# A change to a kernel

A Trainium2 kernel in raw Bass. Each change is traced through the code before it is run; then its result is given, and at the end why.

## The inputs

From the reference program:

~~~python
D_MODEL = 1024
BATCH = 1
SEQ = 256
DEPTH = 1
DEC_BATCH = 8
DEC_SEQ = 1
PAST_LEN = 2048
PAGE_SIZE = 128
N_MIXERS = 2
SSD_EXPAND = 2
SSD_INNER = SSD_EXPAND * D_MODEL
SSD_HEAD_DIM = 64
SSD_HEADS = SSD_INNER // SSD_HEAD_DIM
SSD_GROUPS = 8
SSD_HPG = SSD_HEADS // SSD_GROUPS
SSD_STATE = 128
SSD_CONV = 4
SSD_CHUNK = 128
SSD_GN = SSD_GROUPS * SSD_STATE
SSD_CONV_DIM = SSD_INNER + 2 * SSD_GN
SSD_IN_DIM = SSD_INNER + SSD_CONV_DIM + SSD_HEADS
SC_WIDTH = 3
N_EXPERTS = 32
TOP_K = 4
D_EXPERT = D_MODEL
SWIGLU_LIMIT = 7.0
SWIGLU_ALPHA = 1.702
EPS = 1e-5
kernel_name = 'hybrid_ssd_shortconv_moe_adaln_step'
~~~

The reference program's inputs, by name, type and shape:

~~~text
x_prompt: float32 [1, 256, 1024]
x_sample: float32 [8, 1, 1024]
c_prompt: float32 [1, 1024]
c_sample: float32 [8, 1024]
state_ssm: float32 [8, 32, 64, 128]
state_ssm_conv: float32 [8, 3, 4096]
state_sconv: float32 [8, 2, 1024]
ada_w: float32 [1, 1024, 6144]
ada_b: float32 [1, 6144]
norm1_w: float32 [1, 1024]
norm2_w: float32 [1, 1024]
ssd_w_in: float32 [1024, 6176]
ssd_conv_w: float32 [4, 4096]
ssd_conv_b: float32 [4096]
ssd_dt_bias: float32 [32]
ssd_A_log: float32 [32]
ssd_D: float32 [32]
ssd_norm_w: float32 [2048]
ssd_w_out: float32 [2048, 1024]
sc_w_in: float32 [1024, 3072]
sc_conv_w: float32 [3, 1024]
sc_w_out: float32 [1024, 1024]
router_w: float32 [1, 1024, 32]
router_b: float32 [1, 32]
moe_w_gate_up: float32 [1, 32, 1024, 2048]
moe_b_gate_up: float32 [1, 32, 2048]
moe_w_down: float32 [1, 32, 1024, 1024]
moe_b_down: float32 [1, 32, 1024]
final_norm_w: float32 [1024]
~~~

## The kernel

This version passes the check below. Parts that the changes do not touch are left out, as marked.

~~~python
from contextlib import ExitStack
import concourse.bass as bass
from concourse import mybir
F32 = mybir.dt.float32
I32 = mybir.dt.int32
U32 = mybir.dt.uint32
ALU = mybir.AluOpType
ACT = mybir.ActivationFunctionType
AX = mybir.AxisListType
P = 128
D = 1024
KT = D // P
NP = 256
NS = 8
NT = NP + NS
ROWS = (128, 128, NS)
INNER = 2 * D
HEADS, HD = 32, 64
GROUPS, HPG, STATE = 8, 4, 128
CONV = 4
XC = INNER // P
GC = GROUPS
NCH = XC + 2 * GC
CDIM = NCH * P
CH = 128
NSLOT = 5
NE = 32
TOPK = 4
CAP = 64
MAXPASS = -(-NT // CAP)
# ... lines 31 to 44 left out
NCONV = NCH
UNIT_A = [u for u, (k, _) in enumerate(UNITS) if k == ADA]
def build(nc, io):
    with ExitStack() as ctx:
# ... lines 49 to 52 left out
        mod_d = nc.dram_tensor("mod_d", (9, 4, D), F32, kind="Internal").ap()
        dd_d = nc.dram_tensor("dd_d", (HEADS, 2, NS), F32, kind="Internal").ap()
        acs_d = nc.dram_tensor("acs_d", (HEADS, 2, CH), F32, kind="Internal").ap()
        bc_d = nc.dram_tensor("bc_d", (P, P), F32, kind="Internal").ap()
        BIG = sb("BIG", [P, 24, D])
        XBr = sb("XBr", [P, NCH * NT])
        XT = sb("XT", [P, 3, D])
        SZr = sb("SZr", [P, XC * NT])
        U = sb("U", [P, 10496])
# ... lines 62 to 67 left out
        W = [BIG[:, 8 * i:8 * i + 8, :] for i in range(3)]
        XB = XBr[:, :].rearrange("p (c t) -> p c t", t=NT)
        SZ = SZr[:, :].rearrange("p (c t) -> p c t", t=NT)
# ... lines 71 to 73 left out
        AB = cut(SZr, 0, 1536, u=6)
        MS = cut(SZr, 1536, 1536, u=6)
        dtt = [SZr[0:HEADS, 3072 + i * NT:3072 + (i + 1) * NT] for i in range(4)]
        h1T = cut(U, 0, KT * NT, k=KT)
# ... lines 78 to 80 left out
        HI = U[0:24, 4908:4908 + CDIM]
# ... lines 82 to 84 left out
        ident = sb("ident", [P, P])
        utri = sb("utri", [P, P])
        ones = sb("ones", [P, P])
        PR1 = XBr[:, 5120:5248]
        PR2 = XBr[0:56, 5248:5376]
# ... lines 90 to 95 left out
        m1 = sb("m1", [P, 2, KT, 9])
# ... lines 97 to 100 left out
        dtok = sb("dtok", [P, 4, 32])
# ... lines 102 to 106 left out
        st = sb("st", [P, 16])
# ... lines 108 to 111 left out
        BF = BIG[:, :, :].rearrange("p a b -> p (a b)")
# ... lines 113 to 116 left out
        xdt = BF[:, 12288:14336]
# ... lines 118 to 127 left out
        MB = U[:, 0:8192].rearrange("p (q u f) -> p q u f", q=2, u=4)
        n2b = U[:, 3072:4096]
        scr = U[:, 7168:8192]
        h2 = cut(XBr, 0, 3072, t=3)
# ... lines 132 to 139 stand in the diff
        actT = U[:, 0:512].rearrange("p (c s) -> p c s", c=4)
        bsel = [U[:, 512:576], U[:, 576:640]]
        G = [U[:, 2048 + 192 * i:2240 + 192 * i].rearrange("p (t j) -> p t j", t=3) for i in range(2)]
# ... lines 143 to 148 left out
        SwT = small(3 * P)
        eye = SZr[:, 4096:4096 + NE + 1]
        posx = small(3 * (MAXPASS * NE + 1)).rearrange("p (i t) -> p i t", t=3)
        comb = small(96).rearrange("p (e t) -> p e t", t=3)
        mask = small(96).rearrange("p (t e) -> p t e", t=3)
# ... lines 154 to 156 left out
        oh = small(4 * NE).rearrange("p (k e) -> p k e", k=4)
# ... lines 158 to 168 left out
        PS = [PGU[:, 0, :], PGU[:, 1, :]] + [b[:, :] for b in PSB]
        names = """ld_x ld_c ld_par ld_hist ld_wdt ld_ab ld_hs ld_D ld_rt ld_n2 ld_bd ld_br ld_fn
        consts_pool consts_dve silu_c cT_ps scT_ok par_ps par_ok hist_ps hist_ok ada_ps ms_ok xn_ok xnT_ps h1_act
        h1_dve m1_ps m1_ok dt_ps chunk_ps chunk_evac conv_done silu_done dtTok_ps dtok_ok acs_ps acs_ok
# ... lines 173 to 180 stand in the diff
        ld_w = [sem(f"ld_w{i}") for i in range(3)]
        ld_wo = [sem(f"ld_wo{i}") for i in range(2)]
        ld_bc = [sem(f"ld_bc{i}") for i in range(2)]
        ld_s = [sem(f"ld_s{i}") for i in range(NSLOT)]
        st_s = [sem(f"st_s{i}") for i in range(NSLOT)]
# ... lines 186 to 195 left out
        def dn_src(e, j):
            return dn_w[0, e, 512 * j:512 * j + 512, :] if isinstance(e, int) else \
                dn_w[0, bass.ds(e, 1), 512 * j:512 * j + 512, :].rearrange("o r f -> (o r) f")
        def used(eng, u):
            if UNITS[u][0] == ADA:
# ... lines 201 to 217 stand in the diff
                    sp.dma_start(hsc[:, 0:1], io["ssd_dt_bias"].rearrange("(h o) -> h o", o=1)).then_inc(S["ld_hs"], 16)
                    sp.dma_start(hsc[:, 1:2], io["ssd_A_log"].rearrange("(h o) -> h o", o=1)).then_inc(S["ld_hs"], 16)
                sp.dma_start(Dbc[:], io["ssd_D"].rearrange("(o h) -> o h", o=1).to_broadcast([P, HEADS]))\
                   .then_inc(S["ld_D"], 16)
            sp.dma_start(XBr[0:1, 3072:4096], io["c_prompt"]).then_inc(S["ld_c"], 16)
# ... lines 223 to 233 stand in the diff
                if s == 1:
                    wait("silu_done", NCONV)
                if s >= 2:
                    wait("item_done", 2 * (s - 1))
                src = bass.AP(tensor=bc_d.tensor, offset=s * 2048, ap=[[0, P], [1, 2048]])
                sp.dma_start(BCb[s % 2].rearrange("p j n -> p (j n)"), src).then_inc(ld_bcb[s % 2], 16)
            def load_state(j):
                s, half = divmod(j, 2)
                if j >= NSLOT:
                    sp.wait_ge(st_s[j % NSLOT], 16 * (j // NSLOT))
                sp.dma_start(SR[j % NSLOT], state_rows[s, D * half:D * half + D, :].rearrange("(c p) n -> p c n", p=P))\
# ... lines 245 to 250 stand in the diff
                    for j in range(3):
                        load_state(j)
                if u >= 3:
                    used(sp, u - 3)
                if kind == ADA:
# ... lines 256 to 262 stand in the diff
                    load_bcb(1)
                if j == 3:
                    used(sp, 9)
# ... lines 266 to 284 left out
            src = bass.AP(tensor=mod_d.tensor, offset=0, ap=[[0, P], [1, 3 * D]])
# ... lines 286 to 291 left out
            sp.dma_start(W[0], io["ssd_w_out"][D:2 * D, :].rearrange("(k p) f -> p k f", p=P)).then_inc(ld_wo[1], 16)
# ... lines 293 to 298 left out
            wait("s_hf", 16)
            for j in (2, 3):
                if j == 3:
                    wait("gn_bc", GROUPS)
                load_gu(0, j)
# ... lines 304 to 310 stand in the diff
            npass = sp.value_load(npi[0:1, 0:1], min_val=1, max_val=MAXPASS)
            def load_expert(e, it):
                for j in range(4):
                    sp.wait_ge(S["gu_used"], it * 4 + (j - 3))
                    load_gu(e, j)
                for j in range(2):
                    sp.wait_ge(S["dn_used"], it * 2 + (j - 1))
# ... lines 318 to 329 left out
        def _(pool):
            g = nc.gpsimd
            def wait(name, v):
                pool.wait_ge(S[name], v)
# ... lines 334 to 356 left out
            for half in range(2):
                src = bass.AP(tensor=dd_d.tensor, offset=half * 16, ap=[[0, 64], [32, 16], [1, 16]])
# ... lines 359 to 385 left out
            def decayed(c):
                wait("dcy_ok", c + 1)
# ... lines 388 to 394 stand in the diff
                     .then_inc(S["xdec_ok"], 1)
            wait("ms_ok", 6)
# ... lines 397 to 399 left out
            def load_acs(c):
                used(pool, 9 + c)
                src = bass.AP(tensor=acs_d.tensor, offset=c * CH, ap=[[0, P], [2 * CH, HEADS], [1, CH]])
                g.dma_start(bcA[c], src).then_inc(ld_bc[c], 16)
# ... lines 404 to 418 left out
            for r in range(NSLOT):
                pool.wait_ge(st_s[r], 16 * len(range(r, 16, NSLOT)))
            wait("y_ok", 16)
            g.memset(h2[:, 2, :], 0.0)
            g.memset(BR, 0.0).then_inc(S["ch_pool"], 1)
            wait("ch_pool", 3)
            g.dma_start(BR[0:NE, :], io["moe_b_gate_up"][0]).then_inc(S["ld_br"], 16)
            wait("gn_ps", GROUPS)
            g.dma_start(RWt[:, :, :], io["router_w"][0].rearrange("(k p) e -> p k e", p=P)).then_inc(S["ld_rt"], 16)
            g.dma_start(rb, io["router_b"][0:1, :].to_broadcast([P, NE])).then_inc(S["ld_rt"], 16)
            g.memset(posx, -1.0)
            g.memset(comb, 0.0)
# ... lines 431 to 448 stand in the diff
            a = nc.scalar
            def wait(name, v):
                act.wait_ge(S[name], v)
            def link(ins, k=[0]):
# ... lines 453 to 458 stand in the diff
                wait("ss_ok", n)
                a.activation(st[:, at:at + width], st[:, at:at + width], ACT.Sqrt, bias=st[:, 15:16], scale=1.0 / D)\
                 .then_inc(S["rt3_ok"], 1)
            root(0, 1)
            wait("par_ps", 1)
            a.copy(cw[:], PS[7][:, 0:128])
            a.copy(pv[:], PS[7][:, 128:184]).then_inc(S["par_ok"], 1)
            wait("hist_ps", 1)
            a.copy(HT[:, 0:16, :].rearrange("p c k -> p (c k)"), PS[6][:, 0:384])
# ... lines 468 to 477 stand in the diff
            a.activation(dtt[1], dtt[1], ACT.Exp).then_inc(S["dt_e"], 1)
            wait("dt_u", 1)
            a.activation(dtt[3], dtt[2], ACT.Ln).then_inc(S["dt_l"], 1)
            wait("dt_ok", 1)
            a.activation(dd[:, 1, :], dtt[1][:, NP:NT], ACT.Exp).then_inc(S["dec_ok"], 1)
# ... lines 483 to 488 left out
            def scale_states(j):
                s, half = divmod(j, 2)
                act.wait_ge(ld_s[j % NSLOT], 16 * (j // NSLOT + 1))
                if j == 0:
                    wait("s_ddl", 32)
# ... lines 494 to 499 stand in the diff
                if kind == "z":
                    if n == NCONV:
                        wait("s_acs", 16)
                        wait("dtTok_ps", 1)
                    if n == NCONV + 4:
                        wait("s_mod", 64)
# ... lines 506 to 511 stand in the diff
                        wait("s_out", 48)
                    if n >= 4:
                        wait("conv_done", n - 3)
                    a.copy(RW[:, n % 4, 3:3 + NP], ps[:, 0:NP])
                    a.copy(RW[:, n % 4, 262:SEQR:4], ps[:, NP:NT]).then_inc(S["chunk_evac"], 1)
                    if n >= 1:
                        conv_silu(n - 1)
# ... lines 519 to 524 stand in the diff
            def exp_sums(gr):
                if gr >= 2:
                    wait("y_ps", GROUPS + gr - 1)
                a.activation(CTs[gr % 2], bcA[1][:, HPG * gr:HPG * gr + HPG, :], ACT.Exp).then_inc(S["ce_ok"], 1)
            def copy_b(c):
                wait("xtok_ps", 6 * c + 6)
# ... lines 531 to 533 left out
                a.copy(Btok[:, 512:1024], PS[1]).then_inc(S["btok_ok"], 1)
# ... lines 535 to 565 left out
            def h2_columns(i, t):
                wait("h2T_ps", i + 1)
                R = ROWS[t]
                if t == 2:
                    ins = a.copy(h2T[:, :, NP:NT], PS[5][:, 0:64].rearrange("p (k r) -> p k r", k=KT))
                else:
                    for b in range(2):
                        ins = a.copy(h2T[:, 4 * b:4 * b + 4, 128 * t:128 * t + R],
                                     PS[(6, 0)[t] + b].rearrange("p (k r) -> p k r", k=4))
                ins.then_inc(S["h2T_ok"], 1)
            def exp_logits(i, t):
                R = ROWS[t]
                wait("rt_m", i + 1)
                a.activation(ex[0:R, 0:4], m8[0:R, 0:4], ACT.Exp, bias=m8[0:R, 7:8]).then_inc(S["rt_e"], 1)
            root(6, 2, 1)
# ... lines 581 to 599 stand in the diff
            def expert_out(x):
                for nh in range(2):
                    i = a.copy(osb[64 * x:64 * x + 64, 512 * nh:512 * nh + 512], PS[5][64 * nh:64 * nh + 64, :])
                i.then_inc(S["a_o"], 1)
            wait("gath_ps", 1)
            a.copy(hg, PS[2]).then_inc(S["a_hg"], 1)
            wait("hgT_ps", 1)
            a.copy(hgT.rearrange("p c s -> p (c s)"), PS[3]).then_inc(S["a_hgT"], 1)
# ... lines 608 to 630 left out
        def _(pe):
            t_ = nc.tensor
            def wait(name, v):
                pe.wait_ge(S[name], v)
            def mm(out, lhsT, rhs, start=True, stop=True):
                return t_.matmul(out, lhsT, rhs, start=start, stop=stop)
# ... lines 637 to 641 left out
            wait("ld_par", 64)
            t_.transpose(PS[7][:, 0:128], PR1, ident[:])
            t_.transpose(PS[7][:, 128:184], PR2, ident[0:56, 0:56]).then_inc(S["par_ps"], 1)
            wait("ld_hist", 16)
            wait("scT_ok", 1)
            wait("par_ok", 1)
            for c in range(NCH):
                i = t_.transpose(PS[6 + c // 16][:, 24 * (c % 16):24 * (c % 16) + 24], HI[:, P * c:P * c + P],
# ... lines 650 to 656 stand in the diff
                if a >= 2:
                    wait("ms_ok", a - 1)
# ... lines 659 to 664 stand in the diff
                                      tile_position=(0, 32 * q))
                i.then_inc(S["ada_ps"], 1)
            wait("xn_ok", 3)
            for k in range(KT):
# ... lines 669 to 678 left out
            for u in range(2):
                for hf in range(2):
# ... lines 681 to 690 stand in the diff
            for u, (kind, col) in enumerate(UNITS):
                if u < 2:
                    continue
                if u == 11:
                    wait("bcT_ok", 1)
                    wait("conv_done", NCONV)
# ... lines 697 to 736 left out
            def square_sums(gr):
                wait("sq_ok", gr + 1)
# ... lines 739 to 741 left out
                i.then_inc(S["gn_ps"], 1)
            for c in range(2):
                for b in range(6):
                    first = XC if b >= 4 else 0
                    if c == 0 and b < 2:
                        wait("chunk_evac", 48)
# ... lines 748 to 754 stand in the diff
                    i.then_inc(S["xtok_ps"], 1)
# ... lines 756 to 793 left out
            for b in range(4):
# ... lines 795 to 799 left out
                i.then_inc(S["hf_ps"], 1)
            def group_scale(gr):
                if gr >= 3:
                    wait("gn_ok", gr - 2)
                mm(PS[5 + gr % 3][:, 0:NT], gsel[:, gr, :], gnr).then_inc(S["gn_bc"], 1)
            wait("gn_rc", 1)
            for gr in range(3):
                group_scale(gr)
            wait("hf_ok", 4)
# ... lines 809 to 818 stand in the diff
                    k = 8 * half + k8
                    for q in range(4):
                        i = t_.matmul(PS[4][32 * q:32 * q + NS, 0:256], SZ[:, k, NP:NT], w[:, k8, 256 * q:256 * q + 256],
                                      start=(k == 0), stop=(k == XC - 1), tile_position=(0, 32 * q))
                i.then_inc(S["wo_ps"], 1)
            def h2_turn(i, t):
# ... lines 825 to 830 stand in the diff
            def logits(i, t):
                R = ROWS[t]
                wait("h2T_ok", i + 1)
                if i == 2:
                    wait("rt_m", 1)
                for k in range(KT):
                    ins = mm(PS[(5, 4, 4)[t]][0:R, 32 * t:32 * t + 32], h2T[:, k, CH * t:CH * t + R], RWt[:, k, :],
                             k == 0, k == KT - 1)
                ins.then_inc(S["lg_ps"], 1)
            pe.wait_ge(ld_wo[0], 16)
            for k in range(8):
                wait("gn_ok", k // 2 + 1)
# ... lines 843 to 849 left out
            wait("gn_ok", GROUPS)
            project_samples(1)
# ... lines 852 to 867 stand in the diff
                    mm(PS[6][0:R, 32 * t:32 * t + 32], ones[:, 0:R], mask[:, t2, :], t2 == 0, False)
                mm(PS[6][0:R, 32 * t:32 * t + 32], utri[0:R, 0:R], mask[0:R, t, :], t == 0, True)
            for t in range(3):
# ... lines 871 to 889 stand in the diff
            def gather(x):
# ... lines 891 to 899 left out
            def scatter(it, t):
                pe.wait_ge(S["d_add"], it * 3 + (t + 1))
                for nh in range(2):
                    i = mm(PS[6 + nh], SwT[:, P * t:P * t + P], osb[:, 512 * nh:512 * nh + 512])
                i.then_inc(S["sc_ps"], 1)
            wait("d_G", 1)
# ... lines 906 to 914 stand in the diff
                    pe.wait_ge(S["d_bs"], f + 1)
                    pe.wait_ge(S["a_hgT"], f + 1)
# ... lines 917 to 944 left out
                    if x == 1:
                        pe.wait_ge(S["d_gw"], it * 2 + 2)
                        for t in range(3):
                            i = t_.transpose(PS[2][:, P * t:P * t + P], Gw[:, t, :, :].rearrange("p d j -> p (d j)"),
                                             ident[:])
# ... lines 950 to 969 stand in the diff
            def wait(name, val):
                dve.wait_ge(S[name], val)
            k_ = [0]
            def link(ins):
                k_[0] += 1
                ins.then_inc(S["ch_dve"], 1)
                dve.wait_ge(S["ch_dve"], k_[0])
            v.memset(AB, 0.0)
            v.memset(scT[:], 0.0)
            v.memset(RW[:, :, 0:3], 0.0).then_inc(S["consts_dve"], 1)
            wait("ld_x", 32)
            def rstd(x, at, jk, n):
                for t in range(3):
                    R = ROWS[t]
# ... lines 984 to 993 left out
            for t in range(3):
                R = ROWS[t]
# ... lines 996 to 1008 left out
            src = PS[6].rearrange("p (u hf q r) -> p u hf q r", u=2, hf=2, q=4)
# ... lines 1010 to 1017 left out
            wait("xnT_ps", 1)
# ... lines 1019 to 1024 stand in the diff
            v.scalar_tensor_tensor(dtt[1], dtt[0], -1.0, dtt[0], ALU.mult, ALU.min).then_inc(S["dt_t"], 1)
            wait("dt_e", 1)
            v.tensor_scalar(dtt[2], dtt[1], 1.0, None, ALU.add).then_inc(S["dt_u"], 1)
# ... lines 1028 to 1112 left out
            def y_rows(q):
# ... lines 1114 to 1120 left out
                z = SZ[:, 2 * gr:2 * gr + 2, CH * c:CH * c + CH]
                v.tensor_tensor(z, PS[4 + q % 2][:, 0:256].rearrange("p (m l) -> p m l", m=2), z, ALU.mult)\
                 .then_inc(S["y_ok"], 1)
# ... lines 1124 to 1129 stand in the diff
                else:
                    p3 = pr.rearrange("p (h d) -> p h d", d=HD)
# ... lines 1132 to 1143 stand in the diff
                                    dtok[:, c, 8 * b:8 * b + 8].unsqueeze(2).to_broadcast([P, 8, HD]), ALU.mult)\
                     .then_inc(S["xtok_ok"], 1)
# ... lines 1146 to 1177 left out
            def mix(i, t):
                R = ROWS[t]
                q = t // 2
                wait("wo_ps", i + 2)
                if t == 2:
                    for c in range(4):
                        ins = v.tensor_copy(scr[0:NS, 256 * c:256 * c + 256], PS[4][32 * c:32 * c + NS, 0:256])
                    link(ins)
                    link(v.tensor_tensor(scr[0:NS, :], scr[0:NS, :], MB[0:NS, 1, 0, :], ALU.mult))
                    link(v.tensor_tensor(XT[0:NS, 2, :], XT[0:NS, 2, :], scr[0:NS, :], ALU.add))
                else:
                    for nh in range(2):
                        ins = v.tensor_tensor(PS[2 * t + nh], PS[2 * t + nh], MB[:, 0, 0, 512 * nh:512 * nh + 512],
                                              ALU.mult)
                    link(ins)
                    for nh in range(2):
                        xx = XT[:, t, 512 * nh:512 * nh + 512]
                        ins = v.tensor_tensor(xx, xx, PS[2 * t + nh], ALU.add)
                    link(ins)
                v.tensor_tensor_reduce(scr[0:R, :], XT[0:R, t, :], XT[0:R, t, :], 1.0, 0.0, ALU.mult, ALU.add,
                                       st[0:R, 4 + t:5 + t]).then_inc(S["ss_ok"], 1)
                wait("rt3_ok", i + 2)
                link(v.reciprocal(st[0:R, 4 + t:5 + t], st[0:R, 4 + t:5 + t]))
                link(v.scalar_tensor_tensor(h2[0:R, t, :], XT[0:R, t, :], st[0:R, 4 + t:5 + t], MB[0:R, q, 2, :],
                                            ALU.mult, ALU.mult))
                v.tensor_tensor(h2[0:R, t, :], h2[0:R, t, :], MB[0:R, q, 1, :], ALU.add).then_inc(S["h2_ok"], 1)
            def route(i, t):
                R = ROWS[t]
                wait("lg_ps", i + 1)
# ... lines 1207 to 1209 left out
                v.tensor_scalar(m8[0:R, 7:8], m8[0:R, 0:1], -1.0, None, ALU.mult).then_inc(S["rt_m"], 1)
                link(v.tensor_copy(ixf[0:R, :], ix[0:R, :]))
# ... lines 1212 to 1218 stand in the diff
                link(v.tensor_scalar(ex[0:R, 0:4], ex[0:R, 0:4], ex[0:R, 4:5], None, ALU.mult))
                for k in range(TOPK):
                    ins = v.tensor_scalar(pw[0:R, k, :], iota[0:R, 0:NE], ixf[0:R, k:k + 1], ex[0:R, k:k + 1],
                                          ALU.is_equal, ALU.mult)
                link(ins)
                v.tensor_reduce(comb[0:R, :, t], pw[0:R, :, :].rearrange("p k e -> p e k"), AX.X, ALU.add)\
                 .then_inc(S["rt_p"], 1)
                dve.wait_ge(S["rt_p"], i + 1)
            wait("ld_rt", 32)
            wait("pool_set", 1)
# ... lines 1229 to 1248 stand in the diff
                                       .to_broadcast([P, 3, CAP]), ALU.is_equal)
# ... lines 1250 to 1262 stand in the diff
            wait("np_ok", 1)
            wait("moe_ready", 1)
            npass = dve.value_load(npi[0:1, 0:1], min_val=1, max_val=MAXPASS)
            flat = PGU[:, :, :].rearrange("p a b -> p (a b)")
            def adds(it, t):
                dve.wait_ge(S["sc_ps"], it * 3 + (t + 1))
                R = ROWS[t]
                for nh in range(2):
                    y = acc[0:R, t, 512 * nh:512 * nh + 512]
                    i = v.tensor_tensor(y, y, PS[6 + nh][0:R, :], ALU.add)
                i.then_inc(S["d_add"], 1)
            with dve.Fori(0, npass) as ps:
                with dve.Fori(0, NE // 2) as pair:
                    it = ps * (NE // 2) + pair
# ... lines 1277 to 1283 stand in the diff
                         .then_inc(S["d_guf"], 1)
                        dve.wait_ge(S["d_guf"], f + 2)
                        v.scalar_tensor_tensor(uu, uu, 1.0, gg, ALU.add, ALU.mult).then_inc(S["d_t"], 1)
# ... lines 1287 to 1292 stand in the diff
                                        ALU.mult).then_inc(S["d_gw"], 1)
                        dve.wait_ge(S["d_gw"], f + 1)
                        if x == 0:
                            adds(it, 1)
            def y_rows_out(t):
                R = ROWS[t]
                wait("rt3_ok", 5 + t)
# ... lines 1300 to 1313 stand in the diff
                    y_rows_out(t - 1)
            y_rows_out(2)
# ... lines 1316 to 1326 left out
    arrays, io = {}, {}
# ... lines 1328 to 1332 left out
        io[name] = nc.dram_tensor(f"in_{name}", x.shape, _mybir.dt.from_np(x.dtype), kind="ExternalInput").ap()
    for name, shape in _OUTS:
        io[name] = nc.dram_tensor(f"out_{name}", shape, _mybir.dt.float32, kind="ExternalOutput").ap()
# ... lines 1336 to 1338 left out
~~~

## The check

Each version is built for the chip and then run in the instruction-level simulator with its race detector on. The run must end, and the outputs must be finite and agree with the reference within bounds. A version can fail by a data race, a semaphore race, a deadlock, NaN or inf, wrong values, a read of memory that it has not written, or a refusal by the build. The simulator fills memory that was never written with NaN and refuses most reads of bytes that still belong to an earlier tile.

## Change 1, to the kernel above

~~~diff
--- before.py
+++ after.py
@@ -132,8 +132,7 @@
         acc = cut(XBr, 3072, 3072, t=3)
         BR = XBr[:, 6144:8192]
         h2T = XBr[:, 3072:5184].rearrange("p (k t) -> p k t", k=KT)
-        BD = SZr[0:NE, 2112:3136]
-        combT = SZr[0:NE, 3136:3136 + NT]
+        BD = U[:, 4096:5120]
         hg, gg, uu, sg, aa = [SZr[:, 512 * i:512 * i + 512] for i in range(5)]
         osb = SZr[:, 2560:3584]
         hgT = SZr[:, 3584:4096].rearrange("p (c s) -> p c s", c=4)
@@ -173,8 +172,8 @@
         bcs_ok bcs_ps bcT_ok dt_t dt_e dt_u dt_l dt_ok dec_ok dd_ok s_dd s_ddl s_acs s_bcd tl_ps tl_ok s_tl s_mod s_mb
         s_scaled item_done samp_ok
         xtok_ps xtok_ok btok_ok cb_ps lt_ok exp_ok mt_ok ce_ok cts_ok y_ps y_ok st_ps st_ok dcy_ok xdec_ok lastx
-        hf_ps hf_ok s_hf sq_ok gn_ps gn_rt gn_rc gn_bc gn_ok pool_set ss_ok rt3_ok wo_ps h2_ok h2T_ps h2T_ok lg_ps rt_m rt_e rt_p pos_ps np_ok cmb_ps cmb_ok
-        ai_ps acc_ok moe_ready
+        hf_ps hf_ok s_hf sq_ok gn_ps gn_rt gn_rc gn_bc gn_ok pool_set ss_ok rt3_ok wo_ps h2_ok h2T_ps h2T_ok lg_ps rt_m rt_e rt_p rt_k pos_ps np_ok
+        moe_ready xtok_act
         gu_used gath_ps sc_ps actT_ps hgT_ps swT_ps dn_used d_bs d_guf d_G d_g d_act d_add d_t d_gw a_actT
         a_sig a_hg a_hgT a_swT a_o y_done s_out s_y ch_dve ch_act ch_pool""".split()
         S = {n: sem(n) for n in names}
@@ -201,17 +200,14 @@
                 eng.wait_ge(S["ada_ps"], UNIT_A.index(u) + 1)
             else:
                 eng.wait_ge(S["chunk_ps"], max(n for n, c in enumerate(CHUNKS) if c[0] == u) + 1)
+        def last_bank(t, nh):
+            return PS[((6, 7), (0, 1), (3, 4))[t][nh]]
         block = ctx.enter_context(nc.Block())
         @block.sync
         def _(sp):
             def wait(name, v):
                 sp.wait_ge(S[name], v)
             def small_loads():
-                sp.dma_start(PR1, io["ssd_conv_w"].rearrange("k (c f) -> (k c) f", f=P)).then_inc(S["ld_par"], 16)
-                sp.dma_start(PR2[0:32, :], io["ssd_conv_b"].rearrange("(c f) -> c f", f=P)).then_inc(S["ld_par"], 16)
-                sp.dma_start(PR2[32:40, :], io["norm1_w"][0].rearrange("(c f) -> c f", f=P)).then_inc(S["ld_par"], 16)
-                sp.dma_start(PR2[40:56, :], io["ssd_norm_w"].rearrange("(c f) -> c f", f=P)).then_inc(S["ld_par"], 16)
-                sp.dma_start(HI, io["state_ssm_conv"].rearrange("s k f -> (s k) f")).then_inc(S["ld_hist"], 16)
                 sp.dma_start(WDT[:], io["ssd_w_in"][:, INNER + CDIM:].rearrange("(k p) h -> p k h", p=P))\
                    .then_inc(S["ld_wdt"], 16)
                 with nc.allow_non_contiguous_dma(reason="one value per head"):
@@ -223,11 +219,6 @@
             sp.dma_start(XBr[1:9, 3072:4096], io["c_sample"]).then_inc(S["ld_c"], 16)
             sp.dma_start(XT[:, 0:2, :], io["x_prompt"][0].rearrange("(t p) f -> p t f", p=P)).then_inc(S["ld_x"], 16)
             sp.dma_start(XT[0:NS, 2, :], io["x_sample"][:, 0, :]).then_inc(S["ld_x"], 16)
-            wait("consts_dve", 1)
-            for q in range(4):
-                src = bass.AP(tensor=io["ada_b"].tensor, offset=io["ada_b"].offset + 256 * q,
-                              ap=[[0, 9], [D, 6], [1, 256]])
-                sp.dma_start(AB[32 * q:32 * q + 9, :, :], src).then_inc(S["ld_ab"], 16)
             def load_bcb(s):
                 if s == 0:
                     wait("s_bcd", 16)
@@ -245,6 +236,12 @@
                   .then_inc(ld_s[j % NSLOT], 16)
             for u, (kind, col) in enumerate(UNITS):
                 if u == 1:
+                    wait("consts_dve", 1)
+                    for q in range(4):
+                        src = bass.AP(tensor=io["ada_b"].tensor, offset=io["ada_b"].offset + 256 * q,
+                                      ap=[[0, 9], [D, 6], [1, 256]])
+                        sp.dma_start(AB[32 * q:32 * q + 9, :, :], src).then_inc(S["ld_ab"], 16)
+                if u == 2:
                     small_loads()
                 if u == 8:
                     wait("hist_ps", 1)
@@ -256,7 +253,9 @@
                     src = io["ada_w"][0, :, col * D:(col + 1) * D]
                 else:
                     src = io["ssd_w_in"][:, col:col + D]
-                sp.dma_start(W[u % 3], src.rearrange("(k p) f -> p k f", p=P)).then_inc(ld_w[u % 3], 16)
+                for first, last in ((0, 4), (4, 8)) if u == 1 else ((0, 8),):
+                    sp.dma_start(W[u % 3][:, first:last, :], src[P * first:P * last, :]
+                                 .rearrange("(k p) f -> p k f", p=P)).then_inc(ld_w[u % 3], 16)
             load_bcb(0)
             for j in range(3, 16):
                 if j == 5:
@@ -304,7 +303,7 @@
             wait("wo_ps", 1)
             for j in range(2):
                 load_dn(0, j)
-            wait("wo_ps", 4)
+            wait("wo_ps", 5)
             for j in (0, 1):
                 load_gu(0, j)
             wait("np_ok", 1)
@@ -388,7 +387,7 @@
                 if c == 1:
                     wait("st_ps", GROUPS)
                 for b in range(4):
-                    wait("xtok_ok", 4 * c + b + 1)
+                    wait(("xtok_act", "xtok_ok")[c], b + 1)
                     g.tensor_tensor(xdec[:, 512 * b:512 * b + 512].rearrange("p (h d) -> p h d", d=HD),
                                     xdt[:, 512 * b:512 * b + 512].rearrange("p (h d) -> p h d", d=HD),
                                     dcy[:, c, 8 * b:8 * b + 8].unsqueeze(2).to_broadcast([P, 8, HD]), ALU.mult)\
@@ -431,18 +430,21 @@
             g.memset(SwT, 0.0)
             g.memset(Gw, 0.0)
             g.memset(mask, 0.0).then_inc(S["pool_set"], 1)
-            wait("wo_ps", 4)
-            g.dma_start(BD, io["moe_b_down"][0]).then_inc(S["ld_bd"], 16)
+            wait("wo_ps", 5)
             g.tensor_copy(eye[:, 0:NE], ident[:, 0:NE])
-            g.tensor_copy(eye[:, NE:NE + 1], ident[:, 0:1]).then_inc(S["pool_set"], 1)
-            wait("h2_ok", 3)
+            g.tensor_copy(eye[:, NE:NE + 1], ident[:, 0:1])
+            g.memset(osb, 0.0).then_inc(S["pool_set"], 1)
+            wait("h2_ok", 4)
+            g.memset(BD, 0.0).then_inc(S["ch_pool"], 1)
             g.dma_start(MB[:, 0, 1, :], io["final_norm_w"].rearrange("(o f) -> o f", o=1).to_broadcast([P, D]))\
              .then_inc(S["ld_fn"], 16)
+            wait("ch_pool", 4)
+            g.dma_start(BD[0:NE, :], io["moe_b_down"][0]).then_inc(S["ld_bd"], 16)
             src = bass.AP(tensor=mod_d.tensor, offset=3 * D, ap=[[0, P], [1, D]])
             g.dma_start(MB[:, 0, 3, :], src).then_inc(S["ld_fn"], 16)
             g.dma_start(MB[0:NS, 1, 3, :], mod_d[1:9, 3, :]).then_inc(S["ld_fn"], 16)
-            wait("ai_ps", 3)
-            g.memset(osb, 0.0).then_inc(S["pool_set"], 1)
+            wait("lg_ps", 3)
+            g.memset(acc, 0.0).then_inc(S["pool_set"], 1)
             wait("s_out", 48)
         @block.scalar
         def _(act):
@@ -453,6 +455,11 @@
                 k[0] += 1
                 ins.then_inc(S["ch_act"], 1)
                 act.wait_ge(S["ch_act"], k[0])
+            act.dma_start(PR1, io["ssd_conv_w"].rearrange("k (c f) -> (k c) f", f=P)).then_inc(S["ld_par"], 16)
+            act.dma_start(PR2[0:32, :], io["ssd_conv_b"].rearrange("(c f) -> c f", f=P)).then_inc(S["ld_par"], 16)
+            act.dma_start(PR2[32:40, :], io["norm1_w"][0].rearrange("(c f) -> c f", f=P)).then_inc(S["ld_par"], 16)
+            act.dma_start(PR2[40:56, :], io["ssd_norm_w"].rearrange("(c f) -> c f", f=P)).then_inc(S["ld_par"], 16)
+            act.dma_start(HI, io["state_ssm_conv"].rearrange("s k f -> (s k) f")).then_inc(S["ld_hist"], 16)
             wait("ld_c", 32)
             a.activation(CR, CR, ACT.Silu).then_inc(S["silu_c"], 1)
             def root(at, n, width=3):
@@ -468,10 +475,9 @@
             a.copy(HT[:, 16:32, :].rearrange("p c k -> p (c k)"), PS[7][:, 0:384]).then_inc(S["hist_ok"], 1)
             wait("xnT_ps", 1)
             wait("m1_ok", 1)
-            for k in range(KT):
-                i = a.activation(h1T[:, k, 0:NP], PS[k // 2][:, 256 * (k % 2):256 * (k % 2) + 256], ACT.Identity,
-                                 bias=m1[:, 0, k, 0:1], scale=m1[:, 1, k, 0:1])
-            i.then_inc(S["h1_act"], 1)
+            for k in range(4):
+                a.activation(h1T[:, k, 0:NP], PS[k // 2][:, 256 * (k % 2):256 * (k % 2) + 256], ACT.Identity,
+                             bias=m1[:, 0, k, 0:1], scale=m1[:, 1, k, 0:1]).then_inc(S["h1_act"], 1)
             wait("ld_hs", 32)
             a.activation(hsc[:, 2:3], hsc[:, 1:2], ACT.Exp)
             wait("dt_t", 1)
@@ -494,6 +500,11 @@
                 for c in range(8):
                     i = a.mul(SR[j % NSLOT][:, c, :], SR[j % NSLOT][:, c, :], DDc[:, 8 * half + c, 1, s:s + 1])
                 i.then_inc(S["s_scaled"], 1)
+            def scale_dt(b):
+                wait("xtok_ps", b + 1)
+                for h in range(8 * b, 8 * b + 8):
+                    i = a.mul(xdt[:, HD * h:HD * h + HD], PS[b % 2][:, HD * (h % 8):HD * (h % 8) + HD], dtok[:, 0, h:h + 1])
+                i.then_inc(S["xtok_act"], 1)
             for n, (u, j, kind, c) in enumerate(CHUNKS):
                 wait("chunk_ps", n + 1)
                 ps = PS[n % 4][:, 0:NT]
@@ -506,6 +517,9 @@
                     a.activation(SZ[:, c, :], ps, ACT.Silu).then_inc(S["chunk_evac"], 1)
                     if n > NCONV:
                         scale_states(n - NCONV - 1)
+                if n == NCONV + 15:
+                    scale_dt(0)
+                    scale_dt(1)
                 else:
                     if n == 0:
                         wait("consts_dve", 1)
@@ -519,6 +533,8 @@
                     if n == NCONV - 1:
                         conv_silu(n)
             scale_states(15)
+            scale_dt(2)
+            scale_dt(3)
             def exp_differences(q):
                 wait("lt_ok", q + 1)
                 a.activation(LT[q % GROUPS], LT[q % GROUPS], ACT.Exp).then_inc(S["exp_ok"], 1)
@@ -581,19 +597,13 @@
             h2_columns(0, 2)
             root(4, 3, 1)
             exp_logits(0, 2)
+            a.activation(st[:, 13:14], st[:, 15:16], ACT.Sqrt)
             h2_columns(1, 0)
+            root(5, 4, 1)
+            a.activation(st[:, 14:15], st[:, 15:16], ACT.Exp)
+            h2_columns(2, 1)
             exp_logits(1, 0)
-            root(5, 4, 1)
-            h2_columns(2, 1)
             exp_logits(2, 1)
-            wait("cmb_ps", 1)
-            a.copy(combT, PS[7][0:NE, 0:NT]).then_inc(S["cmb_ok"], 1)
-            for t in range(3):
-                R = ROWS[t]
-                wait("ai_ps", t + 1)
-                for nh in range(2):
-                    i = a.copy(acc[0:R, t, 512 * nh:512 * nh + 512], PS[(0, 4, 0)[t] + nh][0:R, :])
-                i.then_inc(S["acc_ok"], 1)
             wait("moe_ready", 1)
             wait("np_ok", 1)
             npass = act.value_load(npi[0:1, 0:1], min_val=1, max_val=MAXPASS)
@@ -650,7 +660,7 @@
                                  ident[0:24, 0:24])
             i.then_inc(S["hist_ps"], 1)
             def loaded(u):
-                pe.wait_ge(ld_w[u % 3], 16 * (u // 3 + 1))
+                pe.wait_ge(ld_w[u % 3], 16 * (u // 3 + 1 + int(u > 1 and u % 3 == 1)))
             def ada(u):
                 a = UNIT_A.index(u)
                 loaded(u)
@@ -659,6 +669,8 @@
                 if a == 1:
                     wait("hist_ok", 1)
                 for k in range(KT):
+                    if u == 1 and k == KT // 2:
+                        pe.wait_ge(ld_w[1], 32)
                     for q in range(4):
                         i = t_.matmul(PS[5 + 2 * (a % 2)][32 * q:32 * q + 32, 0:256], scT[:, k, :],
                                       W[u % 3][:, k, 256 * q:256 * q + 256], start=(k == 0), stop=(k == KT - 1),
@@ -681,10 +693,10 @@
                     i = t_.transpose(PS[6][:, 128 * (2 * u + hf):128 * (2 * u + hf) + 128],
                                      MS[:, u, 128 * hf:128 * hf + 128], ident[:])
             i.then_inc(S["m1_ps"], 1)
-            wait("h1_act", 1)
-            wait("h1_dve", 1)
             wait("ld_wdt", 16)
             for k in range(KT):
+                wait("h1_act", min(k + 1, 4))
+                wait("h1_dve", max(k - 2, 1))
                 i = mm(PS[7][0:32, 0:NT], WDT[:, k, :], h1T[:, k, :], k == 0, k == KT - 1)
             i.then_inc(S["dt_ps"], 1)
             n = 0
@@ -748,7 +760,7 @@
                     if c == 1 and b < 2:
                         wait("btok_ok", 1)
                     if 2 <= b:
-                        wait("xtok_ok", 4 * c + b - 1)
+                        wait(("xtok_act", "xtok_ok")[c], b - 1)
                     for m in range(4):
                         i = t_.transpose(PS[b % 2][:, P * m:P * m + P],
                                          XB[:, first + 4 * (b - 4 if b >= 4 else b) + m, CH * c:CH * c + CH], ident[:])
@@ -809,10 +821,10 @@
             def project(k, t):
                 w = W[2] if k < 8 else W[0]
                 for nh in range(2):
-                    i = mm(PS[2 * t + nh], SZ[:, k, CH * t:CH * t + CH], w[:, k % 8, 512 * nh:512 * nh + 512],
-                           k == 0, k == XC - 1)
+                    ins = mm(PS[2 * t + nh], SZ[:, k, CH * t:CH * t + CH], w[:, k % 8, 512 * nh:512 * nh + 512],
+                             k == 0, k == XC - 1)
                 if k == XC - 1:
-                    i.then_inc(S["wo_ps"], 1)
+                    ins.then_inc(S["wo_ps"], 1)
             def project_samples(half):
                 w = W[2] if half == 0 else W[0]
                 for k8 in range(8):
@@ -825,6 +837,8 @@
                 R = ROWS[t]
                 wait("h2_ok", i + 1)
                 for k in range(KT):
+                    if i == 2 and k == KT // 2:
+                        wait("h2_ok", 4)
                     out = PS[5][:, 8 * k:8 * k + 8] if t == 2 else PS[(6, 0)[t] + k // 4][:, P * (k % 4):P * (k % 4) + R]
                     ins = t_.transpose(out, h2[0:R, t, P * k:P * k + P], ident[0:R, 0:R])
                 ins.then_inc(S["h2T_ps"], 1)
@@ -852,16 +866,18 @@
             for k in range(8, XC):
                 project(k, 0)
             h2_turn(0, 2)
-            for k in range(8, XC):
-                project(k, 1)
-                if k == 12:
-                    wait("ld_rt", 32)
-                    logits(0, 2)
-                    h2_turn(1, 0)
+            for nh in range(2):
+                for k in range(8, XC):
+                    i = mm(PS[2 + nh], SZ[:, k, CH:2 * CH], W[0][:, k - 8, 512 * nh:512 * nh + 512], False, k == XC - 1)
+                    if nh == 1 and k == 11:
+                        wait("ld_rt", 32)
+                        logits(0, 2)
+                        h2_turn(1, 0)
+                i.then_inc(S["wo_ps"], 1)
             logits(1, 0)
             h2_turn(2, 1)
             logits(2, 1)
-            wait("rt_p", 3)
+            wait("rt_k", 3)
             for t in range(3):
                 R = ROWS[t]
                 for t2 in range(t):
@@ -871,19 +887,6 @@
                 R = ROWS[t]
                 i = mm(PS[6][0:1, 96:128], ones[0:R, 0:1], mask[0:R, t, :], t == 0, t == 2)
             i.then_inc(S["pos_ps"], 1)
-            for t in range(3):
-                R = ROWS[t]
-                i = t_.transpose(PS[7][0:NE, CH * t:CH * t + R], comb[0:R, :, t], ident[0:R, 0:R])
-            i.then_inc(S["cmb_ps"], 1)
-            wait("cmb_ok", 1)
-            wait("ld_bd", 16)
-            for t in range(3):
-                R = ROWS[t]
-                if t == 2:
-                    wait("acc_ok", 1)
-                for nh in range(2):
-                    i = mm(PS[(0, 4, 0)[t] + nh][0:R, :], combT[:, CH * t:CH * t + R], BD[:, 512 * nh:512 * nh + 512])
-                i.then_inc(S["ai_ps"], 1)
             wait("moe_ready", 1)
             wait("np_ok", 1)
             npass = pe.value_load(npi[0:1, 0:1], min_val=1, max_val=MAXPASS)
@@ -906,9 +909,9 @@
             gather(0)
             wait("a_hg", 1)
             turn_rows()
-            wait("acc_ok", 3)
-            wait("pool_set", 3)
+            wait("pool_set", 2)
             wait("ld_br", 16)
+            wait("ld_bd", 16)
             with pe.Fori(0, npass * (NE // 2)) as it:
                 for x in range(2):
                     f = it * 2 + x
@@ -950,20 +953,26 @@
                         i.then_inc(S["swT_ps"], 1)
                     pe.wait_ge(S["a_actT"], f + 1)
                     pe.wait_ge(S["a_o"], f + 1)
+                    for nh in range(2):
+                        mm(PS[5][64 * nh:64 * nh + 64, :], bsel[x], BD[:, 512 * nh:512 * nh + 512], True, False)
                     for j in range(2):
                         pe.wait_ge(dn_ld[j], f * 16 + 16)
                         for k in range(4 * j, 4 * j + 4):
                             for nh in range(2):
                                 i = mm(PS[5][64 * nh:64 * nh + 64, :],
                                        actT[:, k % 4, 64 * (k // 4):64 * (k // 4) + 64],
-                                       BIG[:, 16 + k, 512 * nh:512 * nh + 512], k == 0, k == KT - 1)
+                                       BIG[:, 16 + k, 512 * nh:512 * nh + 512], False, k == KT - 1)
                         i.then_inc(S["dn_used"], 1)
                     if x == 0:
                         scatter(it, 1)
             pe.wait_ge(S["a_o"], npass * NE + 1)
             pe.wait_ge(S["a_swT"], npass * (NE // 2) + 1)
+            pe.wait_ge(S["a_hgT"], npass * NE + 1)
+            pe.wait_ge(S["d_add"], npass * (3 * NE // 2) + 1)
             for t in range(3):
-                scatter(npass * (NE // 2), t)
+                for nh in range(2):
+                    i = mm(last_bank(t, nh), SwT[:, P * t:P * t + P], osb[:, 512 * nh:512 * nh + 512])
+                i.then_inc(S["sc_ps"], 1)
         @block.vector
         def _(dve):
             v = nc.vector
@@ -1019,6 +1028,9 @@
             hs = h1T[:, :, NP:NT]
             link(v.tensor_tensor(hs, PS[4][:, 0:64].rearrange("p (k s) -> p k s", k=KT), m1[:, 1, :, 1:9], ALU.mult))
             v.tensor_tensor(hs, hs, m1[:, 0, :, 1:9], ALU.add).then_inc(S["h1_dve"], 1)
+            for k in range(4, KT):
+                v.tensor_scalar(h1T[:, k, 0:NP], PS[k // 2][:, 256 * (k % 2):256 * (k % 2) + 256],
+                                m1[:, 1, k, 0:1], m1[:, 0, k, 0:1], ALU.mult, ALU.add).then_inc(S["h1_dve"], 1)
             wait("dt_ps", 1)
             wait("ld_hs", 32)
             link(v.tensor_scalar(dtt[0], PS[7][0:32, 0:NT], hsc[:, 0:1], None, ALU.add))
@@ -1124,6 +1136,9 @@
             def state_rows_out(q):
                 c, gr = divmod(q, GROUPS)
                 wait("st_ps", q + 1)
+                if q == 0:
+                    for r in (3, 4):
+                        dve.wait_ge(st_s[r], 16 * len(range(r, 16, NSLOT)))
                 pr = prevT[:, 256 * gr:256 * gr + 256]
                 if c == 0:
                     v.tensor_copy(pr, PS[6 + q % 2][:, 0:256]).then_inc(S["st_ok"], 1)
@@ -1132,12 +1147,10 @@
                     link(v.tensor_tensor(p3, p3, dec1[:, HPG * gr:HPG * gr + HPG].unsqueeze(2)
                                          .to_broadcast([P, HPG, HD]), ALU.mult))
                     v.tensor_tensor(pr, pr, PS[6 + q % 2][:, 0:256], ALU.add).then_inc(S["st_ok"], 1)
-            for r in (3, 4):
-                dve.wait_ge(st_s[r], 16 * len(range(r, 16, NSLOT)))
             for c in range(2):
                 if c == 1:
                     wait("y_ps", GROUPS)
-                for b in range(4):
+                for b in range(4 * c):
                     wait("xtok_ps", 6 * c + b + 1)
                     v.tensor_tensor(xdt[:, 512 * b:512 * b + 512].rearrange("p (h d) -> p h d", d=HD),
                                     PS[b % 2].rearrange("p (h d) -> p h d", d=HD),
@@ -1212,7 +1225,8 @@
                 for k in range(TOPK):
                     ins = v.tensor_scalar(oh[0:R, k, :], iota[0:R, 0:NE], ixf[0:R, k:k + 1], None, ALU.is_equal)
                 link(ins)
-                v.tensor_reduce(mask[0:R, t, :], oh[0:R, :, :].rearrange("p k e -> p e k"), AX.X, ALU.add)
+                v.tensor_reduce(mask[0:R, t, :], oh[0:R, :, :].rearrange("p k e -> p e k"), AX.X, ALU.add)\
+                 .then_inc(S["rt_k"], 1)
                 wait("rt_e", i + 1)
                 link(v.tensor_reduce(ex[0:R, 4:5], ex[0:R, 0:4], AX.X, ALU.add))
                 link(v.reciprocal(ex[0:R, 4:5], ex[0:R, 4:5]))
@@ -1229,20 +1243,35 @@
             mix(0, 2)
             mix(1, 0)
             route(0, 2)
+            for nh in range(2):
+                wait("wo_ps", 4 + nh)
+                xx = XT[:, 1, 512 * nh:512 * nh + 512]
+                link(v.tensor_tensor(PS[2 + nh], PS[2 + nh], MB[:, 0, 0, 512 * nh:512 * nh + 512], ALU.mult))
+                link(v.tensor_tensor(xx, xx, PS[2 + nh], ALU.add))
+                link(v.tensor_tensor_reduce(scr[:, 0:512], xx, xx, 1.0, 0.0, ALU.mult, ALU.add,
+                                            st[:, (12, 5)[nh]:(13, 6)[nh]]))
+            v.tensor_tensor(st[:, 5:6], st[:, 5:6], st[:, 12:13], ALU.add).then_inc(S["ss_ok"], 1)
+            wait("rt3_ok", 4)
+            link(v.reciprocal(st[:, 5:6], st[:, 5:6]))
+            for nh in range(2):
+                cols = slice(512 * nh, 512 * nh + 512)
+                link(v.scalar_tensor_tensor(h2[:, 1, cols], XT[:, 1, cols], st[:, 5:6], MB[:, 0, 2, cols],
+                                            ALU.mult, ALU.mult))
+                v.tensor_tensor(h2[:, 1, cols], h2[:, 1, cols], MB[:, 0, 1, cols], ALU.add).then_inc(S["h2_ok"], 1)
             route(1, 0)
-            mix(2, 1)
             route(2, 1)
             wait("pos_ps", 1)
             for t in range(3):
                 R = ROWS[t]
                 i = v.tensor_tensor(mask[0:R, t, :], mask[0:R, t, :], PS[6][0:R, 32 * t:32 * t + 32], ALU.mult)
             link(i)
-            for t in range(3):
-                R = ROWS[t]
-                for p_ in range(MAXPASS):
-                    i = v.tensor_scalar(posx[0:R, NE * p_:NE * p_ + NE, t], mask[0:R, t, :], -1.0 - CAP * p_, None,
-                                        ALU.add)
-            link(i)
+            def places(p_):
+                for t in range(3):
+                    R = ROWS[t]
+                    ins = v.tensor_scalar(posx[0:R, NE * p_:NE * p_ + NE, t], mask[0:R, t, :], -1.0 - CAP * p_, None,
+                                          ALU.add)
+                link(ins)
+            places(0)
             def gather_matrix(x, i):
                 return v.tensor_tensor(G[x], iota[:].unsqueeze(1).to_broadcast([P, 3, CAP]),
                                        posx[:, bass.ds(i, 1), :].rearrange("p o t -> p (o t)").unsqueeze(2)
@@ -1250,13 +1279,15 @@
             def bias_select(x, e):
                 return v.tensor_copy(bsel[x], eye[:, bass.ds(e, 1)].to_broadcast([P, 64]))
             gather_matrix(0, 0).then_inc(S["d_G"], 1)
+            for p_ in range(1, MAXPASS):
+                places(p_)
             wait("pool_set", 2)
             bias_select(0, 0).then_inc(S["d_bs"], 1)
             link(v.tensor_reduce(cnt[:, 0:1], PS[6][0:1, 96:128], AX.X, ALU.max))
             link(v.tensor_scalar(cnt[:, 1:5], thr[:], cnt[:, 0:1], None, ALU.is_lt))
             link(v.tensor_reduce(cnt[:, 5:6], cnt[:, 1:5], AX.X, ALU.add))
             v.tensor_scalar(npi[:], cnt[:, 5:6], 1.0, None, ALU.add).then_inc(S["np_ok"], 1)
-            wait("acc_ok", 3)
+            wait("pool_set", 3)
             v.tensor_copy(cnt[:, 6:7], cnt[:, 5:6]).then_inc(S["moe_ready"], 1)
             for nm in ("d_guf", "d_add", "a_o", "a_swT"):
                 dve.sem_inc(S[nm], 1)
@@ -1277,7 +1308,6 @@
                     for x in range(2):
                         f = it * 2 + x
                         gather_matrix(1 - x, f + 1).then_inc(S["d_G"], 1)
-                        bias_select(1 - x, pair * 2 + (x + 1)).then_inc(S["d_bs"], 1)
                         dve.wait_ge(S["gu_used"], f * 4 + 4)
                         v.tensor_scalar(gg, flat[:, 0::2], LIMIT, None, ALU.min).then_inc(S["d_g"], 1)
                         v.tensor_scalar(uu, flat[:, 1::2], -LIMIT, LIMIT, ALU.max, ALU.min)\
@@ -1287,6 +1317,7 @@
                         dve.wait_ge(S["d_t"], f + 1)
                         dve.wait_ge(S["a_sig"], f + 1)
                         v.tensor_tensor(aa, uu, sg, ALU.mult).then_inc(S["d_act"], 1)
+                        bias_select(1 - x, pair * 2 + (x + 1)).then_inc(S["d_bs"], 1)
                         adds(it, 2 * x)
                         v.tensor_tensor(Gw[:, :, x, :], G[x], comb[:, bass.ds(pair * 2 + x, 1), :]
                                         .rearrange("p o t -> p (o t)").unsqueeze(2).to_broadcast([P, 3, CAP]),
@@ -1300,14 +1331,20 @@
                 link(v.reciprocal(st[0:R, 8 + t:9 + t], st[0:R, 8 + t:9 + t]))
                 v.scalar_tensor_tensor(XT[0:R, t, :], acc[0:R, t, :], st[0:R, 8 + t:9 + t], MB[0:R, 0, 1, :],
                                        ALU.mult, ALU.mult).then_inc(S["y_done"], 1)
+            wait("ld_fn", 48)
+            dve.wait_ge(S["d_add"], npass * (3 * NE // 2) + 1)
             for t in range(3):
                 R = ROWS[t]
-                adds(npass * (NE // 2), t)
-                dve.wait_ge(S["d_add"], npass * (3 * NE // 2) + (t + 2))
-                if t == 0:
-                    wait("ld_fn", 48)
                 link(v.tensor_tensor(acc[0:R, t, :], acc[0:R, t, :], MB[0:R, t // 2, 3, :], ALU.mult))
                 link(v.tensor_tensor(acc[0:R, t, :], acc[0:R, t, :], XT[0:R, t, :], ALU.add))
+            for t in range(3):
+                R = ROWS[t]
+                dve.wait_ge(S["sc_ps"], npass * (3 * NE // 2) + (t + 1))
+                for nh in range(2):
+                    i = v.tensor_tensor(h2[0:R, t, 512 * nh:512 * nh + 512], last_bank(t, nh)[0:R, :],
+                                        MB[0:R, t // 2, 3, 512 * nh:512 * nh + 512], ALU.mult)
+                link(i)
+                link(v.tensor_tensor(acc[0:R, t, :], acc[0:R, t, :], h2[0:R, t, :], ALU.add))
                 v.tensor_tensor_reduce(h2[0:R, t, :], acc[0:R, t, :], acc[0:R, t, :], 1.0, 0.0, ALU.mult, ALU.add,
                                        st[0:R, 8 + t:9 + t]).then_inc(S["ss_ok"], 1)
                 if t >= 1:
~~~

### Trace

1. Hunks in order.
- BD moves to `U[:, 4096:5120]`; combT goes.
- Semaphores: rt_k and xtok_act are new; cmb_*, ai_ps and acc_ok go.
- `last_bank` is new.
- PR1, PR2 and HI loads move from SP to the scalar queue; the ada_b loads move to u == 1 and small_loads to u == 2.
- The W load for u == 1 is split in two.
- wo_ps waits go 4 to 5.
- Pool: xtok waits, the BD memset and load, osb and acc memsets.
- Scalar: four h1T copies, scale_dt, the chunk loop, the root and activation order, and removal of the acc copies.
- PE: loaded(), per-k h1 waits, xtok waits, the split project(k, 1), rt_k, the bias matmul in PS[5], last scatters in `last_bank`.
- Vector: h1T for k 4..7, the st_s wait moved, `range(4 * c)`, the unrolled mix for t = 1, `places`, a later bias_select, a new tail.

2. W load counts. For u == 1 two DMAs each add 16 on ld_w[1]. `loaded(1)` waits 16*(0+1+0) = 16, and `pe.wait_ge(ld_w[1], 32)` comes at k == 4. Could the 16 be made of increments from both DMAs? The Trainium skill page "DMA: Bandwidth & Descriptors" warns exactly of this: two DMAs in flight on one semaphore can fill the first count early. Both go from SP without a wait between them. So k = 0..3 may read W[1] before the first half has fully landed. This is a possible fault on some schedules; whether the simulator models separate engine completions is not shown. For u = 4 the wait is 16*(1+1+1) = 48, and the total after its load is 32 + 16 = 48, so the later counts agree.

3. Moved small loads. PE waits `ld_par` 64 and `ld_hist` 16; four DMAs and one DMA still feed them, now issued first on the scalar queue with no wait ahead of them. ld_ab still gets four increments after `wait("consts_dve", 1)`, which DVE raises with no dependency on SP. No cycle here.

4. h1T. Scalar raises h1_act four times, for k 0..3. DVE raises h1_dve once for the sample columns and four times for k 4..7. PE at k = 0 waits 1 and 1; at k = 4, 4 and 2; at k = 7, 4 and 5. Each wait matches its producer. k 0..3 uses PS[0..1] and k 4..7 uses PS[2..3], so the two engines stay in different banks.

5. The scalar chunk loop. The new text is
`if n > NCONV:` / `scale_states(n - NCONV - 1)`, then at the indentation of `if kind == "z":` the line `if n == NCONV + 15:` with scale_dt(0) and scale_dt(1), then `else:`. Which `if` owns that `else`? It stands at the same 16 columns as the new `if`, so it belongs to `if n == NCONV + 15:` and no longer to `if kind == "z":`. The text is legal Python, so nothing stops it by syntax.

6. Run the loop with NCONV = 32. For n = 0..31 the kind is a convolution chunk: the z body is skipped, n is not 47, the else body runs as before. The first z chunk is n = 32: `if n == NCONV:` lies inside the z body, and `n == NCONV + 4` and `n > NCONV` do too, so chunks 32..47 are z. At n = 32 the Silu goes into SZ and adds one to chunk_evac (33). Then the else body also runs: `wait("conv_done", n - 3)` is 29, met; RW[:, 0] is overwritten from PS[0]; chunk_evac becomes 34; conv_silu(31) runs a second time.

7. Trip n = 33: the wait is 30, met; then conv_silu(32). Its body is left out, so whether it waits conv_done 33 or indexes past XB is not guessed at. Trips 34 and 35 wait 31 and 32. Trip n = 36 waits `conv_done` >= 33, a printed line: `if n >= 4: wait("conv_done", n - 3)`.

8. Can conv_done reach 33? The DVE lines that raise it are left out, but the readers wait `wait("conv_done", NCONV)` for all of it at u == 11, and there are 32 convolution chunks, each raising it once. Nothing in the diff adds an increment. So the scalar queue stops at n = 36 at the latest. It never reaches scale_dt, xtok_act stays 0, the Pool waits in `wait(("xtok_act", "xtok_ok")[c], b + 1)` stay unmet, and later chunks get no evacuation. Every engine finally waits on Scalar.

9. Does a race come before it? After the first increment of trip 32 (33) the bank PS[0] counts as free, while `a.copy(RW[:, n % 4, 3:3 + NP], ps[:, 0:NP])` still reads it. If PE waits chunk_evac n - 3 for chunk 36, that is 33, and its write to PS[0] is unordered with this copy. The PE wait is left out. In time the copy is short and PE has chunks 33 to 35 before chunk 36, so actual overlap is unlikely, yet a strict detector could report it. The second conv_silu(31) also rewrites a chunk that others may read after silu_done.

10. Remaining places, briefly. For c = 0, DVE's `range(4 * c)` is empty, and the four scale_dt calls raise xtok_act to 4; PE at b = 2..5 waits 1..4. For c = 1 xtok_ok counts 1..4, matching `b - 1` and `b + 1`. These agree by count.

11. wo_ps: samples 1, project(15, 0), then two from the halves; the old end value 4 and new 5 differ by one. DVE waits 4 and 5 for nh 0 and 1, in step. h2_ok: 2 from mix, then 3 and 4; h2_turn(2, 1) waits 3, then 4 at k = 4. In step.

12. BD: Pool memsets rows 0..127 after `wait("h2_ok", 4)`, waits ch_pool 4, then loads 32 rows; ld_bd 16 gates PE. The bias matmul has bsel [128, 64] and BD [128, 512], with start True, then False for k = 0: both groups sit in different 64-partition halves of bank 5, so neither clears the other's bits. Legal. bias_select(1-x) now follows d_act, and PE's bias matmul of x reads bsel[x], while the new write goes to bsel[1-x]. PE has passed f - 1's use, since gu_used of f comes after it. Closed.

13. Weighing. The stall, at n = 36 at the latest, needs no particular schedule and rests on a printed wait. The bank race of step 9 hangs on an unprinted wait and on how strict the detector is; the split-load count of step 2 is only possible. An out-of-range index at build in conv_silu(32) cannot be decided from the page. The forecast is a hang of the scalar queue waiting for a conv_done count that nobody produces, with a race report as the runner-up.

Verdict before the run: it deadlocks (chance of passing: 3 in 100).

### Result

The version failed with a semaphore race.

~~~text
SemaphoreRace: PE (I-1342) waits for semaphore $230 ld_w1 >= 16, which can be met by SP (I-62) (incremented it to 16) and also by SP (I-63) (incremented it to 32): on hardware the wait may pass after either.
~~~

## Trying a fix

Step 2 found it: $230 is ld_w1, PE I-1342 is the wait for 16, and SP I-62 and I-63 are the two half loads. The second half needs its own semaphore. The `else` of step 5 is regained by indenting the scale_dt calls.

~~~diff
--- before.py
+++ after.py
@@ -174,5 +174,5 @@
         xtok_ps xtok_ok btok_ok cb_ps lt_ok exp_ok mt_ok ce_ok cts_ok y_ps y_ok st_ps st_ok dcy_ok xdec_ok lastx
         hf_ps hf_ok s_hf sq_ok gn_ps gn_rt gn_rc gn_bc gn_ok pool_set ss_ok rt3_ok wo_ps h2_ok h2T_ps h2T_ok lg_ps rt_m rt_e rt_p rt_k pos_ps np_ok
-        moe_ready xtok_act
+        moe_ready xtok_act ld_w1b
         gu_used gath_ps sc_ps actT_ps hgT_ps swT_ps dn_used d_bs d_guf d_G d_g d_act d_add d_t d_gw a_actT
         a_sig a_hg a_hgT a_swT a_o y_done s_out s_y ch_dve ch_act ch_pool""".split()
@@ -256,5 +256,5 @@
                 for first, last in ((0, 4), (4, 8)) if u == 1 else ((0, 8),):
                     sp.dma_start(W[u % 3][:, first:last, :], src[P * first:P * last, :]
-                                 .rearrange("(k p) f -> p k f", p=P)).then_inc(ld_w[u % 3], 16)
+                                 .rearrange("(k p) f -> p k f", p=P)).then_inc(S["ld_w1b"] if first else ld_w[u % 3], 16)
             load_bcb(0)
             for j in range(3, 16):
@@ -518,7 +518,7 @@
                     if n > NCONV:
                         scale_states(n - NCONV - 1)
-                if n == NCONV + 15:
-                    scale_dt(0)
-                    scale_dt(1)
+                    if n == NCONV + 15:
+                        scale_dt(0)
+                        scale_dt(1)
                 else:
                     if n == 0:
@@ -661,5 +661,5 @@
             i.then_inc(S["hist_ps"], 1)
             def loaded(u):
-                pe.wait_ge(ld_w[u % 3], 16 * (u // 3 + 1 + int(u > 1 and u % 3 == 1)))
+                pe.wait_ge(ld_w[u % 3], 16 * (u // 3 + 1))
             def ada(u):
                 a = UNIT_A.index(u)
@@ -671,5 +671,5 @@
                 for k in range(KT):
                     if u == 1 and k == KT // 2:
-                        pe.wait_ge(ld_w[1], 32)
+                        wait("ld_w1b", 16)
                     for q in range(4):
                         i = t_.matmul(PS[5 + 2 * (a % 2)][32 * q:32 * q + 32, 0:256], scT[:, k, :],
~~~

Each half now has one DMA and one wait of 16 on its own semaphore, and ld_w1 again rises by 16 per unit, so the later counts fit. The z chunks no longer run the convolution branch. The new name is offset by the removed ones, so the semaphore total should hold. The main risk is a hidden second fault: xdt is now written by Scalar without the st_s waits, and the placement of the state slots is left out. Chance of passing: 62 in 100.

The patched version passed the check.

The pass confirms that the separate semaphore removes the reported race and that the patched lines build and end together; the patched version was not run on a chip. It cures the fault and keeps the split load, with no order beyond it. The indented `scale_dt` calls went in with the same try, so the stall of step 8 was never run alone. The forecast's `xdt` risk rests on left-out slot placement, and no fault showed there.

## Why change 1 failed

The rule is in the message and in the Trainium skill page "DMA: Bandwidth & Descriptors": a DMA's engines post their increments separately, and two DMAs in flight on one semaphore can fill the first count early. Before the change each unit had one DMA on its `ld_w`, and `used(sp, u - 3)` stood before the next one on that slot. A chip could be harmed: by that page, PE could read rows of `W[1]` that have not landed.

The trace in hindsight. Step 2 reached the cause but called it only "a possible fault on some schedules", and step 13 put it below the hang. The list under "The check" names a semaphore race as a failure of its own. Nor was its order against the hang weighed. The call of `ada(1)` is left out, but PE's loop over `UNITS` skips `u < 2`, so that unit is handled ahead of the loop, and its wait comes well before the scalar queue could stop, at n = 36 at the latest.

Steps 5 and 6 read the `else` correctly: it binds to `if n == NCONV + 15:`. The stall that step 8 draws from it was not shown by a run. In the patched version the inner `if` is indented under `if kind == "z":`.

Step 11 miscounts `wo_ps`. `project_samples` increments once per half, so the total is 2 + 1 + 2 = 5; the contributions listed there add up to 4. The waits for 4 and 5 then agree exactly.

To carry over. When one DMA is split into two on the same semaphore, check any wait for the first count: unless the first completion is awaited before the second is issued, the wait can be met by either, and this checker reports that as a semaphore race.
